# A change to a kernel

A Trainium2 kernel in raw Bass. Each change is traced through the code before it is run; then its result is given, and at the end why.

## The inputs

From the reference program:

~~~python
D_MODEL = 2048
BATCH = 1
SEQ = 512
DEPTH = 1
DEC_BATCH = 8
DEC_SEQ = 1
PAST_LEN = 4096
PAGE_SIZE = 128
MIX_WIDTH = D_MODEL
W_LRU = MIX_WIDTH // 2
LRU_HEADS = 8
LRU_HD = W_LRU // LRU_HEADS
CONV_W = 4
LRU_C = 8.0
W_POOL = MIX_WIDTH - W_LRU
POOL_WINDOWS = (2, 4, 8, 16)
POOL_GROUPS = len(POOL_WINDOWS)
POOL_GD = W_POOL // POOL_GROUPS
POOL_BUF = max(POOL_WINDOWS) - 1
D_FF = 4 * D_MODEL
EPS = 1e-6
kernel_name = "hymba_rglru_pool_decode_step"
_drawn_inputs = setup_inputs
def setup_inputs(seed: int = 0) -> dict:
    key = jax.random.key(seed)
    ks = jax.random.split(key, 24)
    f32 = jnp.float32
    nrm = lambda k, s, sc: jax.random.normal(k, s, f32) * sc
    a0 = jax.random.uniform(ks[10], (DEPTH, W_LRU), f32, 0.9, 0.999)
    base = a0 ** (1.0 / LRU_C)
    lru_lambda = jnp.log(base) - jnp.log1p(-base)
    return {
        "x_prompt": nrm(ks[0], (BATCH, SEQ, D_MODEL), 1.0),
        "x_sample": nrm(ks[1], (DEC_BATCH, DEC_SEQ, D_MODEL), 1.0),
        "state_lru_h": nrm(ks[2], (DEPTH, DEC_BATCH, W_LRU), 0.5),
        "state_conv": nrm(ks[3], (DEPTH, DEC_BATCH, CONV_W - 1, W_LRU), 1.0),
        "state_pool": nrm(ks[4], (DEPTH, DEC_BATCH, POOL_BUF, W_POOL), 1.0),
        "norm_mix_g": 1.0 + nrm(ks[5], (DEPTH, D_MODEL), 0.02),
        "w_in": nrm(ks[6], (DEPTH, D_MODEL, 2 * W_LRU + W_POOL), D_MODEL ** -0.5),
        "conv_w": nrm(ks[7], (DEPTH, CONV_W, W_LRU), CONV_W ** -0.5),
        "conv_b": nrm(ks[8], (DEPTH, W_LRU), 0.01),
        "w_rg_a": nrm(ks[9], (DEPTH, LRU_HEADS, LRU_HD, LRU_HD), LRU_HD ** -0.5),
        "b_rg_a": nrm(ks[11], (DEPTH, W_LRU), 0.01),
        "w_rg_x": nrm(ks[12], (DEPTH, LRU_HEADS, LRU_HD, LRU_HD), LRU_HD ** -0.5),
        "b_rg_x": nrm(ks[13], (DEPTH, W_LRU), 0.01),
        "lru_lambda": lru_lambda,
        "w_pool": nrm(ks[14], (DEPTH, POOL_GROUPS, POOL_GD, POOL_GD), POOL_GD ** -0.5),
        "pool_scale": 0.5 + nrm(ks[15], (DEPTH, W_POOL), 0.05),
        "w_out": nrm(ks[16], (DEPTH, MIX_WIDTH, D_MODEL), MIX_WIDTH ** -0.5),
        "norm_mlp_g": 1.0 + nrm(ks[17], (DEPTH, D_MODEL), 0.02),
        "w_up": nrm(ks[18], (DEPTH, D_MODEL, D_FF), D_MODEL ** -0.5),
        "w_down": nrm(ks[19], (DEPTH, D_FF, D_MODEL), D_FF ** -0.5),
        "norm_final_g": 1.0 + nrm(ks[20], (D_MODEL,), 0.02),
    }
def setup_inputs(seed=0):
    import zlib
    import numpy as np
    out = dict(_drawn_inputs(seed))
    spreads = {}
    factors = {'b_rg_a': 23.486, 'b_rg_x': 8.0, 'norm_mlp_g': 3.25, 'norm_final_g': 8.248}
    for name, (base, spread) in spreads.items():
        noise = np.random.default_rng([zlib.crc32(name.encode()), seed]).standard_normal(out[name].shape)
        drawn = base * np.exp(spread * noise) if base else spread * noise
        out[name] = __import__('jax').numpy.asarray(drawn.astype(out[name].dtype))
    for name, factor in factors.items():
        out[name] = (out[name] * factor).astype(out[name].dtype)
    return out
~~~

## The kernel

This version passes the check below. Parts that the changes do not touch are left out, as marked.

~~~python
from contextlib import ExitStack
import concourse.bass as bass
from concourse import mybir
F32 = mybir.dt.float32
F32R = mybir.dt.float32r
ALU = mybir.AluOpType
ACT = mybir.ActivationFunctionType
AX_X = mybir.AxisListType.X
P = 128
D = 2048
KC = D // P
PROMPT = 512
SAMPLES = 8
TOK = PROMPT + SAMPLES
HALF = TOK // 2
W_LRU = 1024
HEADS = W_LRU // P
CONV_W = 4
WINDOWS = (2, 4, 8, 16)
POOL_BUF = 15
GROUPS = 4
EPS = 1e-6
UNIT = 2 * 256
RING = 4
PAIR_UNITS = 8
IN_PAIRS, OUT_PAIRS = 12, 8
HALF_COLS = PROMPT // 2
FF = 8192
KP = KC // 2
UP_PAIRS = FF // 256
# ... lines 31 to 37 stand in the diff
PRODUCT_BANK = (BANK_A, BANK_B, BANK_A, BANK_C, BANK_B, BANK_D, BANK_C)
WARM = 14 * (512,) + 24 * (128,)
# ... lines 40 to 46 stand in the diff
FIRST_FINAL, LAST, LAST_N = len(SEGMENTS) - OUT_PAIRS, len(SEGMENTS) - 1, FINALS[-1]
FIRST_USE, LAST_USE = {}, {}
for _s, (_n, _first, _end) in enumerate(SEGMENTS):
    assert 0 < _end - _first <= WINDOW
    for _kp in range(_first, _end):
        FIRST_USE.setdefault(_kp, _s)
        LAST_USE[_kp] = _s
UP_Q = PRODUCTS * UP_PAIRS
# ... lines 55 to 67 left out
SENT = {}
for _m in range(UP_PAIRS):
    SENT[_m] = SENT.get(_m - 2, 0) + 16 * (3 if in_odd_place(_m) else 2)
# ... lines 71 to 77 stand in the diff
AUX_AT = W_AT + 3 * RING * UNIT * 4
LAST_AT = AUX_AT + 3 * UNIT * 4
ARENA = max(LAST_AT + (1 + SAMPLES + 3 + SAMPLES + POOL_BUF + SAMPLES) * HEADS * 4, AUX_AT + 4 * 2 * 256 * 4)
FORM_SET = FORMS * HALF * 4
PAIR_BYTES = 2 * TOK * 4
STAGE_AT = 6 * 2 * FORM_SET
FREE_Y = 2 * FORM_SET
ROWS_BYTES = KP * 256 * 4
D_ROWS, SHORT_ROWS = WINDOW * 256 * 4, 2 * 256 * 4
D_SLOT = 2 * WINDOW * P * 4
# ... lines 88 to 94 left out
ROWS_OF = {}
# ... lines 96 to 98 left out
    ROWS_OF[_name] = _at
# ... lines 100 to 106 left out
        self.eng, self.sem, self.count, self.shift = eng, sem, 0, 0
# ... lines 108 to 117 left out
        self.shift, self.count = self.saved, self.base + turns * self.per_turn
def build(nc, x_prompt, x_sample, state_lru_h, state_conv, state_pool, norm_mix_g, w_in, conv_w, conv_b,
# ... lines 120 to 122 left out
    with ExitStack() as ctx:
        def sb(name, shape, dt=F32):
            return ctx.enter_context(nc.sbuf_tensor(name, shape, dt))
        def sem(name):
            return ctx.enter_context(nc.semaphore(name))
        sb("arena", [P, ARENA // 4])
        arena_at = nc.sbuf_base - ARENA
        def at_byte(name, offset, shape, dt=F32):
            return nc.alloc_sbuf_tensor_at(name, shape, dt, offset=arena_at + offset)
# ... lines 132 to 139 left out
        aux_raw = at_byte("aux_raw", AUX_AT, [P, UNIT])
# ... lines 141 to 148 left out
        sets = [at_byte(f"forms{o}", o * 2 * FORM_SET, [P, 2, FORMS, HALF], F32R) for o in range(6)]
# ... lines 150 to 158 left out
        slot_at = (Y_LOW_AT + FREE_Y, Y_LOW_AT + FREE_Y + 2 * KP * P * 4, W_AT + 2 * KP * 256 * 4)
        u_high = [at_byte(f"u_high{b}", at, [P, KP, P], F32R) for b, at in enumerate(slot_at)]
        u_low = [at_byte(f"u_low{b}", at + KP * P * 4, [P, KP, P], F32R) for b, at in enumerate(slot_at)]
        parts = at_byte("product_parts", STAGE_AT + 2 * PAIR_BYTES, [P, 4, HALF])
        p1_copy, p5_copy, p57, u2 = (parts[:, n] for n in range(4))
        f_out = [at_byte(f"f_out{b}", STAGE_AT + b * PAIR_BYTES, [P, 4, HALF]) for b in range(2)]
        even_sums = at_byte("even_sums", AUX_AT + KP * P * 4, [P, 3, HALF])
        odd_sums = at_byte("odd_sums", Y_HIGH_AT + FREE_Y + 2 * ROWS_BYTES, [P, 2, HALF])
# ... lines 167 to 173 stand in the diff
        d_even += [at_byte(f"d_even{b}", at, [P, 2, 256]) for b, at in ((2, AUX_AT), (3, AUX_AT + 2 * SHORT_ROWS))]
        d_odd += [at_byte(f"d_odd{b}", at, [P, 2, 256]) for b, at in
                  ((2, AUX_AT + SHORT_ROWS), (3, AUX_AT + 3 * SHORT_ROWS))]
# ... lines 177 to 185 stand in the diff
        ones = sb("ones", [P, P])
        vec = sb("vec", [P, P])
        half_bias = sb("half_bias", [P, 2 * HEADS])
        lru_c = sb("lru_c", [P, 2, HEADS])
        tiny = sb("tiny", [P, 4, HEADS])
        xs_t = sb("xs_t", [P, P])
        xs_rows = sb("xs_rows", [P, P])
# ... lines 193 to 197 left out
        ps = ctx.enter_context(nc.psum_tensor("ps", [P, 8, 512], F32))
        flat = area[:].rearrange("p k t -> p (k t)")
        x_rows = flat[:, 0:4 * D].rearrange("p (t d) -> p t d", t=4)
        STATE_CHUNKS = 3 + SAMPLES
        state_rows = flat[:, 0:STATE_CHUNKS * P].rearrange("p (n f) -> p n f", n=STATE_CHUNKS)
        at = [0]
# ... lines 204 to 213 left out
        at[0] = 0
        pool_in, sum_a, sum_b = work(PEXT), work(PEXT), work(PEXT)
        pooled, head_fix = work(TOK), work(POOL_BUF)
        sample_squares = aux_raw[:].rearrange("p (a t) -> p a t", a=4)
        samples_y, samples_out = xs_rows, xs_t
        x_t_dram = nc.dram_tensor("x_t_spill", (KC, P, PROMPT), F32).ap()
        sums_dram = nc.dram_tensor("sums_spill", (OUT_PAIRS, P, 4, HALF), F32).ap()
# ... lines 221 to 227 stand in the diff
        hi_ready, lo_ready, unit_used = sem("hi_ready"), sem("lo_ready"), sem("unit_used")
# ... lines 229 to 245 left out
                                                       sem("pool_mm"))
# ... lines 247 to 252 stand in the diff
        rows_in = [[sem(f"{which}_rows_in{b}") for b in range(2)] for which in ("even", "odd")]
        t_ready = {r: sem(f"t_ready{r}") for r in (1, 3, 5, 6)}
        u_hi, u_lo, u_used = sem("u_hi"), sem("u_lo"), sem("u_used")
        p1_copied, p5_copied, p57_ready, u2_ready = sem("p1_copied"), sem("p5_copied"), sem("p57_ready"), sem("u2_ready")
        c11_ready, c_ready, f_relu, f_ready = sem("c11_ready"), sem("c_ready"), sem("f_relu"), sem("f_ready")
        f_out_sent = [sem(f"f_out_sent{b}") for b in range(2)]
# ... lines 259 to 267 stand in the diff
        last_added = sem("last_added")
        halves_scaled, half_total, half_mean, half_root, half_rstd = (
            sem("halves_scaled"), sem("half_total"), sem("half_mean"), sem("half_root"), sem("half_rstd"))
        states_stored = sem("states_stored")
# ... lines 272 to 289 left out
        def blocks_at(q):
# ... lines 291 to 293 left out
            else:
                seg = (q - UP_Q) // PRODUCTS
                first, end = SEGMENTS[seg][1:]
# ... lines 297 to 301 left out
        def slot_of(q):
            if q < UP_Q:
                return u_high[q % SLOTS][:], u_low[q % SLOTS][:]
            first, end = SEGMENTS[(q - UP_Q) // PRODUCTS][1:]
            return d_high[q % SLOTS][:, 0:end - first, :], d_low[q % SLOTS][:, 0:end - first, :]
        def halves(v):
            return v.rearrange("p (a t) -> p a t", a=2)
        def column(name, c, step=None):
            return vec[:, bass.ds(ROWS_OF[name] + c, 1)]
        w_in_v = w_in[0].rearrange("(k p) e -> p k e", p=P)
# ... lines 312 to 317 stand in the diff
            return slot if slot < HEADS else HEADS + 2 * pool_group((slot - HEADS) // 2) + slot % 2
        block = ctx.enter_context(nc.Block())
        @block.sync
        def _(sp):
# ... lines 322 to 338 stand in the diff
                    sp.wait_ge(lo_ready, 8 * n + (j - 3))
                    sp.sem_inc(loads, 1)
                sp.dma_start(raw[:, j % RING, :].rearrange("p (k e) -> p k e", k=2), src).then_inc(raw_in[j % RING], 16)
            def load_heads(i):
                sp.dma_start(aux_raw[:, 0:256].rearrange("p (h e) -> p h e", h=2),
                             w_rg_a[0, bass.ds(2 * i, 2)].rearrange("h p e -> p h e")).then_inc(aux_in, 16)
                sp.dma_start(aux_raw[:, 256:512].rearrange("p (h e) -> p h e", h=2),
# ... lines 346 to 348 left out
            def heads_turn(i, first):
                for j in range(RING + 2 if first else 0, PAIR_UNITS):
                    load_x_unit(i, j)
                if first:
                    sp.wait_ge(small_t, 1)
# ... lines 354 to 395 left out
            for seg, (n, first, end) in enumerate(SEGMENTS):
                for i, rows in enumerate((d_even, d_odd)):
# ... lines 398 to 401 left out
                    elif seg == 2:
                        sp.wait_ge(u_used, UP_Q)
                    elif seg == 3:
                        sp.wait_ge(u_lo, first_q(2))
                    else:
                        sp.wait_ge(u_lo, first_q(seg - 2) + (4 if i == 0 else 7))
                    sp.dma_start(rows[rows_set(seg)][:, 0:end - first, :],
                                 w_down_v[:, i, first:end, 256 * n:256 * n + 256]).then_inc(d_rows_in[i][seg % 4], 16)
            for m, (c, t) in enumerate(OUT_TILES):
                sp.wait_ge(y_even if m % 2 == 0 else y_odd, m // 2 + 1)
                sp.dma_start(y_prompt[0, t * P:(t + 1) * P, c * 512:(c + 1) * 512], y_rows[:, m, :]).then_inc(y_stored, 16)
            sp.wait_ge(y_even, 9)
            sp.dma_start(y_sample.rearrange("b s (c f) -> (b s c) f", f=P), samples_out[:]).then_inc(y_stored, 16)
            sp.wait_ge(y_stored, 16 * 17)
        @block.gpsimd
        def _(pool):
            pool.memset(ident[:], 0.0).then_inc(ident_ready, 1)
# ... lines 419 to 426 stand in the diff
                if k == STATE_CHUNKS + 1:
# ... lines 428 to 431 left out
                    pool.dma_start(state_rows[0:96, 1:3, :],
# ... lines 433 to 438 stand in the diff
            for s in spilled:
                pool.wait_ge(s, 16 * 4)
            def load_x2(o):
                pool.dma_start(x2[o % 2][:, :, 0:PROMPT],
                               x_t_dram[2 * o:2 * o + 2].rearrange("k p t -> p k t")).then_inc(x_back[o % 2], 16)
# ... lines 444 to 446 left out
            rows = aux_raw[:].rearrange("p (n f) -> p n f", n=4)
            pool.dma_start(lru_prompt[0, 0, :].rearrange("(c f) -> c f", f=P), rows[0:8, 0, :]).then_inc(states_stored, 16)
            pool.dma_start(lru_sample[0].rearrange("b (c f) -> (b c) f", f=P), rows[8:72, 0, :]).then_inc(states_stored, 16)
            pool.dma_start(conv_prompt[0, 0].rearrange("k (c f) -> (k c) f", f=P), rows[0:24, 1, :]).then_inc(states_stored, 16)
            for b in range(SAMPLES):
                pool.dma_start(conv_sample[0, b, 2, :].rearrange("(c f) -> c f", f=P),
                               rows[24 + 8 * b:32 + 8 * b, 1, :]).then_inc(states_stored, 16)
            pool.dma_start(pool_prompt[0, 0].rearrange("k (c f) -> (k c) f", f=P), rows[0:120, 2, :]).then_inc(states_stored, 16)
            for b in range(SAMPLES):
                pool.dma_start(pool_sample[0, b, POOL_BUF - 1, :].rearrange("(c f) -> c f", f=P),
                               rows[8 * b:8 * b + 8, 3, :]).then_inc(states_stored, 16)
            for o in range(OUT_PAIRS):
                pool.wait_ge(pair_evac, 5 + o)
                pool.dma_start(sums_dram[o], x2[o % 2][:].rearrange("p k (a t) -> p (k a) t", a=2)).then_inc(x2_out[o % 2], 16)
                if o < OUT_PAIRS - 2:
                    pool.wait_ge(blocks_ready, 2 * o + 2)
# ... lines 463 to 485 stand in the diff
                pool.dma_start(parts_dram[m, :, 0], f_high).then_inc(split_sent, 16)
                pool.dma_start(to[:, 0:4, :], f_out[m % 2][:]).then_inc(f_out_sent[m % 2], 16)
                if not in_odd_place(m):
                    pool.dma_start(to[:, 4:FORMS, :], (end_sums if m == UP_PAIRS - 1 else even_sums)[:]).then_inc(f_out_sent[m % 2], 16)
                else:
                    pool.dma_start(to[:, 4:6, :], odd_sums[:]).then_inc(f_out_sent[m % 2], 16)
# ... lines 492 to 510 stand in the diff
                    if SENT_FOR[kp] == seg:
                        load_forms(kp)
# ... lines 513 to 519 stand in the diff
                    pool.wait_ge(u_used, first_q(FIRST_FINAL))
                else:
                    pool.wait_ge(f_out_sent[0], SENT[UP_PAIRS - 2])
                    pool.wait_ge(f_out_sent[1], SENT[UP_PAIRS - 1])
                pool.dma_start(x3[n][:].rearrange("p k (a t) -> p (k a) t", a=2), sums_dram[n]).then_inc(x3_in[i], 16)
            pool.wait_ge(states_stored, 16 * (6 + 2 * SAMPLES))
        @block.tensor
        def _(pe):
            def unit(n, j, buf, high, low):
# ... lines 529 to 531 left out
                for kk in range(2):
                    k = 2 * j + kk
                    first, last = k == 0, k == KC - 1
                    for t in range(2):
                        wh, wl = (w[:, s, kk, t * P:(t + 1) * P] for w in (w_high, w_low))
# ... lines 537 to 542 left out
                        for a in range(2):
                            out = ps[:, 4 * buf + 2 * t + a, 0:HALF]
                            mm = pe.matmul(out, wl, high[:, k, a * HALF:(a + 1) * HALF], start=False, stop=last)
                mm.then_inc(unit_used, 1)
            def split_product(banks, w_col, terms, done):
                for a in range(2):
                    out = ps[:, banks + a, 0:HALF]
                    for m, (slot, col) in enumerate(terms):
                        wh, wl = aux_high[:, col:col + P], aux_low[:, col:col + P]
                        xh = y_high[:, bass.ds(slot, 1), a * HALF:(a + 1) * HALF]
                        xl = y_low[:, bass.ds(slot, 1), a * HALF:(a + 1) * HALF]
                        pe.matmul(out, wh, xh, start=(m == 0), stop=False)
                        pe.matmul(out, wh, xl, start=False, stop=False)
                        mm = pe.matmul(out, wl, xh, start=False, stop=(m == len(terms) - 1))
# ... lines 557 to 568 left out
            def pool_product(n):
# ... lines 570 to 573 left out
                slots = (HEADS + 2 * n, HEADS + 2 * n + 1)
                for t in range(2):
# ... lines 576 to 582 stand in the diff
                for t in range(4):
# ... lines 584 to 595 stand in the diff
            pe.wait_ge(xs_lo, 1)
            for j in range(PAIR_UNITS):
                if 1 <= j < PAIR_UNITS - 1:
                    turn_x(2 * j + 2)
                    turn_x(2 * j + 3)
                if j == PAIR_UNITS - 1:
                    pe.wait_ge(x_staged, KC)
# ... lines 603 to 611 left out
                    for b in range(SAMPLES):
                        mm = pe.transpose(ps[:, 5 + b // 4, 120 * (b % 4):120 * (b % 4) + 120], state_rows[0:120, 3 + b, :],
# ... lines 614 to 661 left out
            for m, (rows, last) in enumerate(((72, lru_last[:]), (88, conv_last[:]), (120, pool_last[:, 0:POOL_BUF, :]),
                                              (64, pool_last[:, POOL_BUF:POOL_BUF + SAMPLES, :]))):
                pe.transpose(ps[0:rows, 4 + m, 0:P], last.rearrange("p j c -> p (j c)"), ident[:]).then_inc(last_t, 1)
# ... lines 665 to 672 left out
            def product(m, r):
                q = PRODUCTS * m + (LAST_ORDER.index(r) if m == ALL_M - 1 else r)
                form, bank_at = PRODUCT_FORM[r], 4 * (m % 2) + PRODUCT_BANK[r]
                out = ps[:, bank_at, 0:HALF]
                wh, wl = slot_of(q)
                tiles = [(s_high[k], s_low[k]) for k in range(KP)]
                if m >= UP_PAIRS:
# ... lines 680 to 689 stand in the diff
                if m >= 2 and r == 5:
# ... lines 691 to 693 left out
                if r == 4:
# ... lines 695 to 708 stand in the diff
            for n in WARM:
                x = s_high[0][:, S3:S3 + (2 if n > HALF else 1), 0:min(n, PROMPT // 2)]
                pe.matmul(ps[:, BANK_D, 0:n], s_high[0][:, A11, 0:P], x, start=True, stop=True)
            for m in range(UP_PAIRS):
                if m == 1:
                    pe.wait_ge(mean_ready, 2)
                for r in range(PRODUCTS):
                    product(m, r)
                    if m == 0 and r == 2:
                        pe.wait_ge(sq_summed, OUT_PAIRS)
                        pe.wait_ge(pair_evac, 12)
                        for a in range(2):
                            for t in range(2):
                                mm = pe.matmul(ps[:, 4 + a, 0:HALF], ones[:], scratch[:, 2 + t, a * HALF:(a + 1) * HALF],
                                               start=(t == 0), stop=(t == 1))
                        mm.then_inc(total_ready, 1)
# ... lines 725 to 729 left out
            def totals(half, col, tiles):
                for t in (2 * half, 2 * half + 1):
                    for a in range(2):
                        mm = pe.matmul(ps[:, 0, col + t:col + t + 1], scratch[:, tiles + a, t * P:(t + 1) * P], ones[:, 0:1],
                                       start=(a == 0), stop=(a == 1))
                return mm
            def turn_back(m):
# ... lines 737 to 746 left out
                for f in range(4):
                    mm = pe.transpose(ps[:, OUT_BANKS[m % 7], f * P:(f + 1) * P], x3[2 * c + f // 2][:, f % 2, t * P:(t + 1) * P],
# ... lines 749 to 771 left out
            pe.transpose(ps[:, 0, P:2 * P], samples_y[:], ident[:]).then_inc(y_t, 1)
# ... lines 773 to 778 stand in the diff
                    act.wait_ge(unit_used, 8 * n + (j - 3))
                act.activation(w_high[:, j % RING].rearrange("p k e -> p (k e)"), raw[:, j % RING, :],
                               ACT.Copy).then_inc(hi_ready, 1)
            def convert_aux(m, landed, user, used):
                act.wait_ge(aux_in, landed)
                if user is not None:
                    act.wait_ge(user, used)
                act.activation(aux_high[:], aux_raw[:], ACT.Copy).then_inc(aux_hi, 1)
            def root(m):
                act.wait_ge(mean_ready, m)
# ... lines 789 to 795 stand in the diff
                                   accum_out=sq_parts[:, t, b:b + 1]).then_inc(sumsq_ready, 1)
# ... lines 797 to 926 left out
            def weights_high(q):
# ... lines 928 to 930 left out
                else:
                    act.wait_ge(u_used, q - SLOTS + 1)
# ... lines 933 to 940 left out
            def f_free(m):
                seg = m - UP_PAIRS
# ... lines 943 to 949 stand in the diff
                    act.wait_ge(f_out_sent[m % 2], SENT[m - 2])
                else:
                    act.wait_ge(x2_out[m], 16 * (OUT_PAIRS // 2))
                    act.wait_ge(out_sq, OUT_PAIRS - 1 + m)
                    act.wait_ge(blocks_ready, 2 * (OUT_PAIRS - 1 + m))
            def up_copies(q):
                m, r = divmod(q, PRODUCTS)
                if r == 3:
                    act.wait_ge(u_used, PRODUCTS * m + 1)
# ... lines 959 to 1010 left out
            def last_square(tile, half):
                at = slice(half * HALF, (half + 1) * HALF)
                act.activation(scratch[:, tile, at], x3[LAST_N][:, tile, at], ACT.Square).then_inc(out_sq, 1)
            def last_scale(half):
                act.wait_ge(out_sq, 2 * OUT_PAIRS + 1 + 2 * half)
                at = slice(half * HALF, (half + 1) * HALF)
# ... lines 1017 to 1024 left out
            def y_tile(m):
                act.wait_ge(half_rstd, 1 + OUT_TILES[m][1] // 2)
                act.wait_ge(y_t, m + 1)
                act.activation(y_rows[:, m, :], ps[:, OUT_BANKS[m % 7], :], ACT.Copy,
                               scale=r_final[:, 3, OUT_TILES[m][1]:OUT_TILES[m][1] + 1]).then_inc(y_even, 1)
# ... lines 1030 to 1075 left out
        def _(dve):
# ... lines 1077 to 1221 left out
            def softplus(part):
                lam = vec[:, ROWS_OF["lam"]:ROWS_OF["lam"] + HEADS]
# ... lines 1224 to 1261 left out
            lam = vec[:, ROWS_OF["lam"]:ROWS_OF["lam"] + HEADS]
            b_a = ROWS_OF["b_a"]
# ... lines 1264 to 1333 left out
            def pool_steps(n, j):
# ... lines 1335 to 1337 left out
                if j == 3:
# ... lines 1339 to 1357 left out
                    src, dst, other, width = pool_in, sum_a, sum_b, 1
                    while width < w:
# ... lines 1360 to 1362 left out
                        src, dst, other, width = dst, other, dst, 2 * width
# ... lines 1364 to 1437 left out
            for n in range(OUT_PAIRS):
                for j in range(PAIR_UNITS):
# ... lines 1440 to 1449 left out
                    if n == 1 and j == 2:
                        dve.wait_ge(last_t, 4)
                        for m, rows in enumerate((72, 88, 120, 64)):
                            dve.tensor_copy(aux_raw[0:rows, m * P:(m + 1) * P], ps[0:rows, 4 + m, 0:P]).then_inc(last_copied, 1)
# ... lines 1454 to 1461 left out
            def block_sums(m, r):
                q = PRODUCTS * m
                b11, b12, b21, b22, sum_at = blocks_at(q)
                if m < UP_PAIRS:
                    landed, count = (rows_in[0][m % 2], rows_in[1][m % 2]), 16 * (m // 2 + 1)
                else:
                    seg = m - UP_PAIRS
# ... lines 1469 to 1474 stand in the diff
                        dve.wait_ge(u_hi, q - 1)
                        dve.wait_ge(u_lo, q - 1)
                    dve.tensor_tensor(sum_at, b12, b11, ALU.subtract).then_inc(t_ready[1], 1)
                if r == 3:
                    dve.wait_ge(landed[1], count)
                    dve.wait_ge(t_ready[1], m + 1)
                    dve.tensor_tensor(b12, b22, b12, ALU.subtract).then_inc(t_ready[3], 1)
                if r == 5:
                    dve.wait_ge(t_ready[3], m + 1)
                    dve.wait_ge(u_hi, q + 2)
                    dve.wait_ge(u_lo, q + 2)
# ... lines 1486 to 1491 left out
            def weights_low(q):
# ... lines 1493 to 1496 left out
                high, low = slot_of(q)
                dve.tensor_tensor(low, weights_of(q), high.bitcast(F32), ALU.subtract).then_inc(u_lo, 1)
            def up_sums(q):
                m, r = divmod(q, PRODUCTS)
                if r == 6 and m < ALL_M - 1:
                    dve.wait_ge(p5_copied, m + 1)
                    dve.wait_ge(u_used, PRODUCTS * m + 4)
# ... lines 1504 to 1506 left out
                if r == 1:
                    dve.wait_ge(p1_copied, m)
                    dve.wait_ge(u_used, PRODUCTS * m - 1)
# ... lines 1510 to 1512 left out
                if r == 2:
                    c = m - 1
                    seg = c - UP_PAIRS
                    dve.wait_ge(u_used, PRODUCTS * m)
                    dve.wait_ge(u2_ready, m)
# ... lines 1518 to 1524 stand in the diff
                        dve.wait_ge(x2_out[c], 16 * (OUT_PAIRS // 2))
# ... lines 1526 to 1571 left out
            def split_low(m):
                dve.wait_ge(f_summed, m + 1)
                for n, (part, first, end) in enumerate(split_parts(m)):
                    dve.wait_ge(split_hi, split_count(m) + n + 1)
                    if end == FORMS:
                        settle()
                    ins = dve.tensor_tensor(part.bitcast(F32R), part, f_high[:, first:end, :], ALU.subtract)
                    if end < FORMS:
                        step(ins)
# ... lines 1581 to 1587 stand in the diff
            def final(i):
                if i == 0:
# ... lines 1590 to 1595 left out
            def final_half(half):
                at = slice(half * HALF, (half + 1) * HALF)
                dve.wait_ge(out_sq, 2 * OUT_PAIRS - 1)
                dve.wait_ge(final_sq, OUT_PAIRS - 2)
                dve.tensor_tensor(scratch[:, 2:4, at], scratch[:, 2:4, at], scratch[:, 0:2, at], ALU.add).then_inc(final_sq, 1)
# ... lines 1601 to 1650 left out
            def y_tile(m):
                dve.wait_ge(half_rstd, 1 + OUT_TILES[m][1] // 2)
                dve.wait_ge(y_t, m + 1)
                dve.tensor_scalar(y_rows[:, m, :], ps[:, OUT_BANKS[m % 7], :],
                                  r_final[:, 3, OUT_TILES[m][1]:OUT_TILES[m][1] + 1], None, ALU.mult).then_inc(y_odd, 1)
# ... lines 1656 to 1674 left out
            dve.wait_ge(states_stored, 16 * (6 + 2 * SAMPLES))
# ... lines 1676 to 1684 left out
            dve.wait_ge(u_used, ALL_Q)
            dve.tensor_tensor(x[:, 1, :], ps[:, bank_of + BANK_C, 0:HALF], x[:, 1, :], ALU.add).then_inc(x3_ready, 1)
            dve.wait_ge(x3_ready, OUT_PAIRS)
            dve.tensor_tensor(by_sample[2], tails[0], tails[0], ALU.mult).then_inc(samples_sq, 1)
# ... lines 1689 to 1698 stand in the diff
        "w_down", "norm_final_g"]
_OUTS = [(1, 512, 2048), (8, 1, 2048), (1, 1, 1024), (1, 1, 3, 1024), (1, 1, 15, 1024), (1, 8, 1024), (1, 8, 3, 1024),
# ... lines 1701 to 1712 left out
    for i, shape in enumerate(_OUTS):
# ... lines 1714 to 1717 left out
~~~

## The check

Each version is built for the chip and then run in the instruction-level simulator with its race detector on. The run must end, and the outputs must be finite and agree with the reference within bounds. A version can fail by a data race, a semaphore race, a deadlock, NaN or inf, wrong values, a read of memory that it has not written, or a refusal by the build. The simulator fills memory that was never written with NaN and refuses most reads of bytes that still belong to an earlier tile.

## Change 1, to the kernel above

~~~diff
--- before.py
+++ after.py
@@ -31,7 +31,7 @@
 DOWN_KP = FF // 256
 PRODUCTS, FORMS = 7, 7
 SLOTS, WINDOW, D_SETS = 3, 6, 8
-PIECES = ((0, 3), (3, FORMS))
+PIECES, PIECES_1 = ((0, 3), (3, FORMS)), ((0, 3), (4, 5), (5, FORMS), (3, 4))
 A11, S3, A12, A22, S1, S2, S4 = range(FORMS)
 PRODUCT_FORM = (A11, S1, A12, S3, S4, S2, A22)
 BANK_A, BANK_C, BANK_B, BANK_D = range(4)
@@ -40,7 +40,7 @@
 PRODUCT_OPENS = (True, True, False, True, False, True, False)
 IN_ORDER, LAST_ORDER = tuple(range(PRODUCTS)), (0, 1, 2, 4, 5, 3, 6)
 CUTS = ((0, 6, 12, 18, 24, 28, 32), (0, 6, 12, 18, 22, 26, 32), (0, 2, 8, 14, 20, 26, 32), (0, 2, 8, 14, 20, 26, 32),
-        (0, 3, 9, 15, 21, 26, 32), (0, 4, 10, 16, 22, 26, 32), (0, 4, 10, 16, 22, 26, 32), (0, 5, 11, 17, 23, 27, 32))
+        (0, 3, 9, 15, 21, 26, 32), (0, 3, 9, 15, 21, 26, 32), (0, 4, 10, 16, 22, 26, 32), (0, 5, 11, 17, 23, 27, 32))
 ROUNDS = 4 * ((2, 3, 4, 5, 6, 7, 0, 1),) + ((2, 3, 4, 5, 6, 1, 7, 0), (7, 6, 2, 3, 0, 4, 5, 1))
 SEGMENTS = [(n, CUTS[n][g], CUTS[n][g + 1]) for g, order in enumerate(ROUNDS) for n in order]
 FINALS = ROUNDS[-1]
@@ -71,7 +71,7 @@
 GROUP_ORDER = sorted(range(4), key=lambda c: max(FINALS.index(2 * c), FINALS.index(2 * c + 1)))
 GROUP_READY = [max(FINALS.index(2 * c), FINALS.index(2 * c + 1)) + 1 for c in GROUP_ORDER]
 OUT_TILES = [(c, 2 * half + t) for half in range(2) for c in GROUP_ORDER for t in range(2)]
-OUT_BANKS, LATE_TOTALS = (1, 2, 3, 4, 6, 7, 5), 3
+OUT_BANKS, LATE_TOTALS = (1, 2, 3, 4, 6, 7, 5), 5
 HALF_COLUMNS = ((0, 2), (2, 5))
 H_HIGH_AT, H_LOW_AT, WORK_AT, Y_HIGH_AT, Y_LOW_AT = (n * KC * TOK * 4 for n in range(5))
 W_AT = 5 * KC * TOK * 4
@@ -167,7 +167,7 @@
         odd_sum = at_byte("odd_sum", Y_LOW_AT + FREE_Y + 2 * ROWS_BYTES, [P, HALF])
         end_sums = at_byte("end_sums", STAGE_AT, [P, 3, HALF])
         f_forms = [at_byte(f"f_forms{b}", at, [P, 2, FORMS, HALF], F32R) for b, at in ((0, Y_HIGH_AT + FREE_Y), (1, W_AT))]
-        f_forms += sets[1:] + [at_byte("f_forms7", Y_HIGH_AT, [P, 2, FORMS, HALF], F32R)]
+        f_forms = [f_forms[0], sets[1], f_forms[1]] + sets[2:] + [at_byte("f_forms7", Y_HIGH_AT, [P, 2, FORMS, HALF], F32R)]
         d_sum = at_byte("d_sum", Y_HIGH_AT + 2 * FREE_Y, [P, WINDOW, P])
         d_even = [at_byte(f"d_even{b}", at, [P, WINDOW, 256]) for b, at in enumerate((0, AUX_AT))]
         d_odd = [at_byte(f"d_odd{b}", at, [P, WINDOW, 256]) for b, at in enumerate((D_ROWS, Y_LOW_AT))]
@@ -177,9 +177,9 @@
         d_high = [at_byte(f"d_high{b}", at, [P, WINDOW, P], F32R) for b, at in enumerate(slot_at)]
         d_low = [at_byte(f"d_low{b}", at + D_SLOT // 2, [P, WINDOW, P], F32R) for b, at in enumerate(slot_at)]
         part_out = [at_byte(f"part_out{b}", Y_LOW_AT + D_ROWS + b * PAIR_BYTES, [P, 4, HALF]) for b in range(2)]
-        x3_at = [slot_at[1] + D_SLOT] + [at + b * PAIR_BYTES for at in (Y_HIGH_AT + FREE_Y, W_AT) for b in range(3)] + [STAGE_AT]
+        x3_at = [slot_at[1] + D_SLOT] + [at + b * PAIR_BYTES for at in (Y_HIGH_AT + FREE_Y, 2 * FORM_SET) for b in range(3)] + [STAGE_AT]
         x3 = {n: at_byte(f"x3_{n}", at, [P, 2, TOK]) for n, at in zip(FINALS, x3_at)}
-        y_rows = at_byte("y_rows", 2 * FORM_SET, [P, 16, PROMPT])
+        y_rows = at_byte("y_rows", 4 * FORM_SET, [P, 16, PROMPT])
         rstd = sb("rstd", [P, TOK])
         scratch = sb("scratch", [P, 4, TOK])
         ident = sb("ident", [P, P])
@@ -221,7 +221,9 @@
         parts_dram = nc.dram_tensor("f_parts_spill", (DOWN_KP, P, 2, FORMS, HALF), F32).ap()
         f_high = scratch[:].rearrange("p k (a t) -> p (k a) t", a=2)[:, 0:FORMS, :]
         vectors_in, xs_in, states_in = sem("vectors_in"), sem("xs_in"), sem("states_in")
-        x_in = [sem(f"x_in{b}") for b in range(4)]
+        x_in = [None] + [sem(f"x_in{b}") for b in range(1, 4)]
+        x_first = [sem(f"x_first{n}") for n in range(2)]
+        vectors_pool = sem("vectors_pool")
         raw_in = [sem(f"raw_in{s}") for s in range(RING)]
         loads = sem("loads")
         aux_in, aux_hi, aux_lo = sem("aux_in"), sem("aux_hi"), sem("aux_lo")
@@ -247,6 +249,8 @@
         last_ready, last_t, last_copied = sem("last_ready"), sem("last_t"), sem("last_copied")
         x_back = [sem(f"x_back{b}") for b in range(2)]
         x2_out = [sem(f"x2_out{b}") for b in range(2)]
+        def sums_sent(count):
+            return 16 * (OUT_PAIRS // 2 + count)
         pair_evac = sem("pair_evac")
         blocks_ready, sums_ready, out_sq, sq_summed = sem("blocks_ready"), sem("sums_ready"), sem("out_sq"), sem("sq_summed")
         s_hi, s_lo = sem("s_hi"), sem("s_lo")
@@ -259,9 +263,11 @@
         f_sq, r2_ready = sem("f_sq"), sem("r2_ready")
         d_rows_in = [[sem(f"d_{which}_in{b}") for b in range(4)] for which in ("even", "odd")]
         f_summed, split_hi, split_sent = sem("f_summed"), sem("split_hi"), sem("split_sent")
-        forms_in = [[sem(f"forms_in{kp}_{piece}") for piece in range(len(PIECES))] for kp in range(D_SETS)]
-        sums_sent = [sem(f"sums_sent{b}") for b in range(2)]
-        x3_in, x3_ready = [sem(f"x3_in{i}") for i in range(OUT_PAIRS)], sem("x3_ready")
+        forms_in = [[sem(f"forms_in{kp}_{piece}") for piece in range(len(PIECES_1 if kp == 1 else PIECES))]
+                    for kp in range(D_SETS)]
+        x3_in, x3_ready = x_back + [sem(f"x3_in{i}") for i in range(2, OUT_PAIRS)], sem("x3_ready")
+        def x3_landed(i):
+            return 16 * (OUT_PAIRS // 2 + 1) if i < 2 else 16
         final_sq, final_scaled = sem("final_sq"), sem("final_scaled")
         y_t, y_even, y_odd = sem("y_t"), sem("y_even"), sem("y_odd")
         y_stored, samples_sq, samples_ready = sem("y_stored"), sem("samples_sq"), sem("samples_ready")
@@ -312,6 +318,11 @@
         w_out_v = w_out[0].rearrange("(k p) e -> p k e", p=P)
         w_up_v = w_up[0].rearrange("(u i p) e -> p i u e", p=P, i=2)
         w_down_v = w_down[0].rearrange("(u i p) e -> p i u e", p=P, i=2)
+        def small_rows(name):
+            a = ROWS_OF[name]
+            return aux_raw[a:a + {"conv_w": CONV_W * HEADS, "g_mix": KC, "g_mlp": KC, "g_final": KC}.get(name, HEADS), 0:P]
+        def by_tile(v):
+            return v.rearrange("(c f) -> c f", f=P)
         def pool_group(n):
             return len(WINDOWS) - 1 - n
         def y_row(slot):
@@ -322,17 +333,13 @@
             def load_x(b):
                 sp.dma_start(x_rows[:, :, b * 512:(b + 1) * 512],
                              x_prompt[0, :, b * 512:(b + 1) * 512].rearrange("(t p) d -> p t d", p=P)).then_inc(x_in[b], 16)
-            load_x(0)
-            for name, src in (("g_mix", norm_mix_g[0]), ("g_mlp", norm_mlp_g[0]), ("g_final", norm_final_g),
-                              ("conv_b", conv_b[0]), ("b_a", b_rg_a[0]), ("b_x", b_rg_x[0]),
-                              ("lam", lru_lambda[0]), ("pool_scale", pool_scale[0])):
-                rows = src.rearrange("(c f) -> c f", f=P)
-                a = ROWS_OF[name]
-                sp.dma_start(aux_raw[a:a + rows.shape[0], 0:P], rows).then_inc(vectors_in, 16)
-            a = ROWS_OF["conv_w"]
-            sp.dma_start(aux_raw[a:a + CONV_W * HEADS, 0:P],
-                         conv_w[0].rearrange("k (c f) -> (k c) f", f=P)).then_inc(vectors_in, 16)
-            sp.dma_start(xs_rows[:], x_sample.rearrange("b s (c f) -> (b s c) f", f=P)).then_inc(xs_in, 16)
+            def load_x_first(n):
+                sp.dma_start(x_rows[:, :, n * 256:(n + 1) * 256],
+                             x_prompt[0, :, n * 256:(n + 1) * 256].rearrange("(t p) d -> p t d", p=P)).then_inc(x_first[n], 16)
+            load_x_first(0)
+            for name, src in (("b_a", b_rg_a[0]), ("b_x", b_rg_x[0]), ("lam", lru_lambda[0])):
+                sp.dma_start(small_rows(name), by_tile(src)).then_inc(vectors_in, 16)
+            load_x_first(1)
             def load(n, j, src, first=False):
                 if not first:
                     sp.wait_ge(hi_ready, 8 * n + (j - 3))
@@ -419,8 +426,8 @@
             pool.wait_ge(ident_ready, 1)
             pool.affine_select(out=ident[:], in_=ident[:], compare_op=ALU.not_equal, fill=1.0, base=0,
                                pattern=[[-1, P]], channel_multiplier=1).then_inc(ident_ready, 1)
-            pool.dma_start(conv_sample[0, :, 0:2, :], state_conv[0, :, 1:3, :]).then_inc(states_stored, 16)
-            pool.dma_start(pool_sample[0, :, 0:POOL_BUF - 1, :], state_pool[0, :, 1:POOL_BUF, :]).then_inc(states_stored, 16)
+            pool.dma_start(small_rows("conv_b"), by_tile(conv_b[0])).then_inc(vectors_pool, 16)
+            pool.dma_start(small_rows("pool_scale"), by_tile(pool_scale[0])).then_inc(vectors_pool, 16)
             for k in range(KC):
                 pool.wait_ge(x_staged, k + 1)
                 pool.dma_start(x_t_dram[k], scratch[:, k % 4, 0:PROMPT]).then_inc(spilled[k % 4], 16)
@@ -433,6 +440,8 @@
                                    state_conv[0].rearrange("(t b) k (c f) -> (b k c) t f", t=2, f=P)).then_inc(states_in, 16)
                     pool.dma_start(state_rows[0:120, 3:11, :],
                                    state_pool[0].rearrange("b k (c f) -> (k c) b f", f=P)).then_inc(states_in, 16)
+            pool.dma_start(conv_sample[0, :, 0:2, :], state_conv[0, :, 1:3, :]).then_inc(states_stored, 16)
+            pool.dma_start(pool_sample[0, :, 0:POOL_BUF - 1, :], state_pool[0, :, 1:POOL_BUF, :]).then_inc(states_stored, 16)
             pool.wait_ge(pooled_lo, 4)
             pool.wait_ge(pooled_hi, 4)
             pool.wait_ge(last_ready, 1)
@@ -463,23 +472,28 @@
                     pool.wait_ge(out_sq, o + 1)
                     pool.wait_ge(x2_out[o % 2], 16 * (o // 2 + 1))
                     load_x2(o + 2)
-            def load_forms(kp, pieces=range(len(PIECES))):
+            def load_piece(kp, piece):
+                first, end = (PIECES_1 if kp == 1 else PIECES)[piece]
+                pool.dma_start(f_forms[kp % D_SETS][:, :, first:end, :].bitcast(F32),
+                               parts_dram[kp, :, :, first:end, :]).then_inc(forms_in[kp % D_SETS][piece], 16)
+            def load_forms(kp):
+                pool.wait_ge(split_sent, 16 * (kp + 1))
+                pool.wait_ge(f_out_sent[kp % 2], SENT[kp])
                 if kp == 0:
                     pool.wait_ge(u_lo, UP_Q - PRODUCTS)
                 elif kp == 1:
-                    pool.wait_ge(u_lo, UP_Q)
-                elif kp < D_SETS and 1 not in pieces:
                     pool.wait_ge(u_used, UP_Q - 3)
-                elif kp < D_SETS:
+                else:
                     pool.wait_ge(u_used, UP_Q)
                 if kp >= 4:
                     pool.wait_ge(u_used, first_q(SENT_FOR[kp] + 1))
-                pool.wait_ge(split_sent, 16 * (kp + 1))
-                pool.wait_ge(f_out_sent[kp % 2], SENT[kp])
-                for piece in pieces:
-                    first, end = PIECES[piece]
-                    pool.dma_start(f_forms[kp % D_SETS][:, :, first:end, :].bitcast(F32),
-                                   parts_dram[kp, :, :, first:end, :]).then_inc(forms_in[kp % D_SETS][piece], 16)
+                load_piece(kp, 0)
+                load_piece(kp, 1)
+                if kp == 1:
+                    pool.wait_ge(u_used, UP_Q - 1)
+                    load_piece(kp, 2)
+                    pool.wait_ge(u_used, UP_Q)
+                    load_piece(kp, 3)
             def send_f(m):
                 pool.wait_ge(f_ready, m + 1)
                 to = parts_dram[m, :, 1]
@@ -492,19 +506,18 @@
                     pool.dma_start(to[:, 6, :], odd_sum[:]).then_inc(f_out_sent[m % 2], 16)
             for m in range(UP_PAIRS - 2):
                 send_f(m)
-            load_forms(0)
-            load_forms(2, (0,))
-            load_forms(1)
-            load_forms(2, (1,))
-            load_forms(3)
-            send_f(UP_PAIRS - 2)
+            for kp in range(3):
+                load_forms(kp)
             def send_sums(seg):
                 pool.wait_ge(c_ready, UP_PAIRS + seg + 1)
                 pool.wait_ge(c11_ready, UP_PAIRS + seg + 1)
                 pool.dma_start(sums_dram[SEGMENTS[seg][0]].rearrange("p r t -> p (r t)"),
                                part_out[seg % 2][:].rearrange("p r t -> p (r t)"),
-                               accum_op=ALU.add).then_inc(sums_sent[seg % 2], 16)
+                               accum_op=ALU.add).then_inc(x2_out[seg % 2], 16)
             for seg in range(FIRST_FINAL):
+                if seg == 1:
+                    send_f(UP_PAIRS - 2)
+                    load_forms(3)
                 if seg == SUMS_SEG:
                     send_f(UP_PAIRS - 1)
                 for kp in range(4, DOWN_KP):
@@ -513,7 +526,7 @@
                 send_sums(seg)
             for i, n in enumerate(FINALS):
                 before = max(seg for seg in range(FIRST_FINAL) if SEGMENTS[seg][0] == n)
-                pool.wait_ge(sums_sent[before % 2], 16 * (before // 2 + 1))
+                pool.wait_ge(x2_out[before % 2], sums_sent(before // 2 + 1))
                 if i == 0:
                     pool.wait_ge(u_lo, first_q(2))
                 elif i < OUT_PAIRS - 1:
@@ -576,7 +589,9 @@
                     split_product(4 * (n % 2) + 2 * t, None, [(slots[k], k * 256 + t * P) for k in range(2)],
                                   pool_mm if t == 1 else None)
             def turn_x(k):
-                if k % 4 == 0:
+                if k < 4 and k % 2 == 0:
+                    pe.wait_ge(x_first[k // 2], 16)
+                elif k % 4 == 0:
                     pe.wait_ge(x_in[k // 4], 16)
                 if k >= 3:
                     pe.wait_ge(x_staged, k - 2)
@@ -584,12 +599,14 @@
                     mm = pe.transpose(ps[:, 4 + k % 3, t * P:(t + 1) * P], x_rows[:, t, k * P:(k + 1) * P], ident[:])
                 mm.then_inc(x_t, 1)
             pe.wait_ge(ident_ready, 2)
-            for k in range(3):
+            for k in range(2):
                 turn_x(k)
-            pe.wait_ge(vectors_in, 16 * 9)
+            pe.wait_ge(vectors_pool, 16 * 2)
+            pe.wait_ge(vectors_in, 16 * 7)
             pe.transpose(ps[:, 3, 0:VECTORS], aux_raw[0:VECTORS, 0:P], ident[0:VECTORS, 0:VECTORS]).then_inc(small_t, 1)
             pe.wait_ge(xs_in, 16)
             pe.transpose(ps[:, 3, P:2 * P], xs_rows[:], ident[:]).then_inc(small_t, 1)
+            turn_x(2)
             turn_x(3)
             pe.wait_ge(small_copied, 2)
             pe.wait_ge(xs_hi, 1)
@@ -680,10 +697,9 @@
                     _, first, end = SEGMENTS[m - UP_PAIRS]
                     tiles = [(v[:, 0], v[:, 1]) for v in (f_forms[kp % D_SETS] for kp in range(first, end))]
                     for kp in range(first, end):
-                        if FIRST_USE[kp] == m - UP_PAIRS and r < 2:
-                            pe.wait_ge(forms_in[kp % D_SETS][r], 16 * (kp // D_SETS + 1))
+                        if FIRST_USE[kp] == m - UP_PAIRS and r in ((0, 1, 4, 6) if kp == 1 else (0, 1)):
+                            pe.wait_ge(forms_in[kp % D_SETS][(0, 1, 4, 6).index(r)], 16 * (kp // D_SETS + 1))
                 pe.wait_ge(u_hi, q + 1)
-                pe.wait_ge(u_lo, q + 1)
                 if m >= 2 and r == 0:
                     pe.wait_ge(c11_ready, m - 1)
                     pe.wait_ge(c_ready, m - 1)
@@ -695,14 +711,18 @@
                     pe.wait_ge(p5_copied, m + 1)
                 if r == 6:
                     pe.wait_ge(p57_ready, m + 1)
-                for k, (high, low) in enumerate(tiles):
-                    if m == 0 and r == 0:
+                steps = [(kind, k) for kind in range(3) for k in range(len(tiles))]
+                if q == 0 or 1 <= m < UP_PAIRS:
+                    steps = [(kind, k) for k in range(len(tiles)) for kind in range(3)]
+                for at, (kind, k) in enumerate(steps):
+                    if q == 0 and kind == 0:
                         pe.wait_ge(s_hi, 2 * k + 2)
                         pe.wait_ge(s_lo, 2 * k + 2)
-                    xh, xl, last = high[:, form, :], low[:, form, :], k == len(tiles) - 1
-                    pe.matmul(out, wh[:, k, :], xh, start=(PRODUCT_OPENS[r] and k == 0), stop=False, skip_group_check=True)
-                    pe.matmul(out, wh[:, k, :], xl, start=False, stop=False, skip_group_check=True)
-                    mm = pe.matmul(out, wl[:, k, :], xh, start=False, stop=last, skip_group_check=True)
+                    if kind == 2 and k == 0:
+                        pe.wait_ge(u_lo, q + 1)
+                    w, x = wl if kind == 2 else wh, tiles[k][1 if kind == 1 else 0]
+                    mm = pe.matmul(out, w[:, k, :], x[:, form, :], start=(PRODUCT_OPENS[r] and at == 0), stop=at == len(steps) - 1,
+                                   skip_group_check=True)
                 mm.then_inc(u_used, 1)
             pe.wait_ge(pair_evac, 11)
             pe.wait_ge(s_hi, 2)
@@ -773,6 +793,11 @@
         @block.scalar
         def _(act):
             order = Order(act, act_order)
+            act.dma_start(small_rows("g_mix"), by_tile(norm_mix_g[0])).then_inc(vectors_in, 16)
+            act.dma_start(small_rows("conv_w"), conv_w[0].rearrange("k (c f) -> (k c) f", f=P)).then_inc(vectors_in, 16)
+            act.dma_start(xs_rows[:], x_sample.rearrange("b s (c f) -> (b s c) f", f=P)).then_inc(xs_in, 16)
+            act.dma_start(small_rows("g_mlp"), by_tile(norm_mlp_g[0])).then_inc(vectors_in, 16)
+            act.dma_start(small_rows("g_final"), by_tile(norm_final_g)).then_inc(vectors_in, 16)
             def convert(n, j, first=False):
                 act.wait_ge(raw_in[j % RING], 32 * n + 16 * (j // RING + 1))
                 if not first:
@@ -789,7 +814,8 @@
                 act.activation(scratch[:, 1, :], scratch[:, 0, :], ACT.Sqrt).then_inc(root_ready, 1)
             def squares(j):
                 b = j // 2
-                act.wait_ge(x_in[b], 16)
+                for landed in x_first if b == 0 else x_in[b:b + 1]:
+                    act.wait_ge(landed, 16)
                 for t in (2 * (j % 2), 2 * (j % 2) + 1):
                     act.wait_ge(sumsq_ready, 4 * b + t + 1)
                     act.activation(ps[:, 7, :], x_rows[:, t, b * 512:(b + 1) * 512], ACT.Square,
@@ -943,7 +969,7 @@
                 if seg >= FIRST_FINAL + 2:
                     act.wait_ge(x3_ready, seg - FIRST_FINAL - 1)
                 elif seg >= 2:
-                    act.wait_ge(sums_sent[seg % 2], 16 * (seg // 2))
+                    act.wait_ge(x2_out[seg % 2], sums_sent(seg // 2))
                 elif m >= UP_PAIRS:
                     act.wait_ge(u_used, UP_Q)
                 elif m >= 2:
@@ -1469,6 +1495,8 @@
                     landed, count = (d_rows_in[0][seg % 4], d_rows_in[1][seg % 4]), 16 * (seg // 4 + 1)
                 if r == 1:
                     dve.wait_ge(landed[0], count)
+                    if m == UP_PAIRS + 4:
+                        dve.wait_ge(f_out_sent[0], SENT[UP_PAIRS - 2])
                     if m == 0:
                         dve.wait_ge(states_stored, 16 * (6 + 2 * SAMPLES))
                     else:
@@ -1518,7 +1546,7 @@
                     if seg >= FIRST_FINAL + 2:
                         dve.wait_ge(x3_ready, seg - FIRST_FINAL - 1)
                     elif seg >= 2:
-                        dve.wait_ge(sums_sent[seg % 2], 16 * (seg // 2))
+                        dve.wait_ge(x2_out[seg % 2], sums_sent(seg // 2))
                     elif 2 <= c < UP_PAIRS:
                         dve.wait_ge(f_out_sent[c % 2], SENT[c - 2])
                     elif c < 2:
@@ -1581,7 +1609,7 @@
                 ins.then_inc(f_ready, 1)
             def pair_final(i):
                 seg, x = FIRST_FINAL + i, x3[FINALS[i]][:].rearrange("p k (a t) -> p (k a) t", a=2)
-                dve.wait_ge(x3_in[i], 16)
+                dve.wait_ge(x3_in[i], x3_landed(i))
                 dve.wait_ge(c_ready, UP_PAIRS + seg + 1)
                 dve.wait_ge(c11_ready, UP_PAIRS + seg + 1)
                 dve.tensor_tensor(x, part_out[seg % 2][:], x, ALU.add).then_inc(x3_ready, 1)
@@ -1689,10 +1717,10 @@
             dve.wait_ge(samples_sq, 3)
             dve.tensor_tensor(sample_squares[:, 0, :], sample_squares[:, 0, :], sample_squares[:, 2, :],
                               ALU.add).then_inc(samples_sq, 1)
-            y_tile(1)
-            y_tile(3)
+            for m in (1, 3, 5):
+                y_tile(m)
             half_norm(1)
-            for m in range(5, 16, 2):
+            for m in range(7, 16, 2):
                 y_tile(m)
 _INS = ["x_prompt", "x_sample", "state_lru_h", "state_conv", "state_pool", "norm_mix_g", "w_in", "conv_w", "conv_b",
         "w_rg_a", "b_rg_a", "w_rg_x", "b_rg_x", "lru_lambda", "w_pool", "pool_scale", "w_out", "norm_mlp_g", "w_up",
~~~

### Trace

1. The hunks in order.
 - `PIECES_1`: four pieces for kp 1.
 - `CUTS[5]`: segment windows.
 - `LATE_TOTALS` 3 to 5.
 - `f_forms`: entries 1 and 2 swapped.
 - `x3_at`, `y_rows`: new addresses.
 - `x_first`, `vectors_pool`: new semaphores.
 - `sums_sent`, `x3_in`: now counts on `x2_out` and `x_back`.
 - `small_rows`: vector loads spread over SP, ACT and Pool.
 - Two `states_stored` copies moved later.
 - `load_forms`, `send_f(30)`: new order and waits.
 - `turn_x`: new waits, and tile 2 later.
 - `product`: matmul order, and the `u_lo` wait moved.
 - `squares`, `f_free`, `block_sums`: waits.
 - DVE tail: tile 5 ahead of `half_norm(1)`.

2. Start loads. SP adds 3 to `vectors_in`, ACT adds `g_mix`, `conv_w`, `g_mlp`, `g_final`: 7, and `wait_ge(vectors_in, 16 * 7)` is the full total, so the order between queues is immaterial. Pool gives 2 and PE waits 32 on `vectors_pool`. All nine row groups are written before the transpose. Later writers of `aux_raw` wait `small_t`. Closed.

3. x tiles. `x_first[0]` brings columns 0..255 (k 0, 1), `x_first[1]` brings 256..511 (k 2, 3). `turn_x(0)` and `turn_x(2)` wait for them, k=4 waits `x_in[1]`. `squares` for b=0 waits both. Can `x_in[0] = None` be used? `load_x(0)` is gone; the remaining calls are left out. Tile 2 goes to bank 6, the small transposes to bank 3; no wait lies between them on a later tile.

4. `states_stored`: 2 + 1 + 1 + 1 + 8 + 1 + 8 = 22 = 6 + 16. Unchanged total.

5. Shared counts. `x2_out[b]` gets 4 increments from the out pairs, 64. The first `send_sums` gives 80, and `sums_sent(1)` = 16*5 = 80. Seg 2 waits 80, seg 3 waits 80 on the other, seg 39 waits 16*(4+19) = 368. Could the wait of 64 for c < 2 be met by a later sum? `send_sums(0)` waits `c_ready` 33 and `c11_ready` 33, long after it. `x_back[b]` reaches 64, then 80 by `x3_in[0]` or `[1]`, and `x3_landed` is 80 for i < 2. Closed.

6. Layout. FORM_SET = 7*260*4 = 7280. `sets[1]` is 14560..29120, `sets[2]` from 29120, `sets[3]` from 43680, `sets[4]` from 58240. kp 1 now goes to `sets[1]`, kp 2 to W_AT. W_AT holds rows of pair 31; kp 2 waits `u_used` UP_Q, and each product waits `u_lo` q+1 before finishing, so the rows have been converted.

7. kp 1 pieces against the reads of pair 31. Forms by product are 0, 4, 2, 1, 6, 5, 3. At UP_Q-3 products 0..3 are done, freeing 0, 4, 2, 1: pieces (0,3) and (4,5) are legal. At UP_Q-1 forms 6 and 5 are free: (5,7). At UP_Q form 3: (3,4). PE reads them in seg 0: r=0 waits piece 0, r=1 piece 1 (form 4), r=4 piece 2 (form 6, then 5), r=6 piece 3 (form 3). kp 9 uses only semaphores 0 and 1, reaching 32, as the wait asks. Closed.

8. Windows. Round 0: n=5 now takes 0..2, seg 3. kp 3 is first used at seg 4, last at seg 11 instead of 10. kp 11 shares its slot and is first needed at seg 14 (n=0, 6..11), which leaves room. kp 9 is last used at seg 19; kp 17 first at seg 22. kp 15 last at 27; kp 23 first at 30. kp 21 last at seg 35; kp 29 first at seg 40. Widths stay at most 6. The lines of `SENT_FOR` are left out; every slot has a gap of at least two segments.

9. `send_f(30)` is delayed until after `send_sums(0)`. What bytes does it still read? `odd_sums` is at Y_HIGH+30944. `d_sum` starts at Y_HIGH+29120 with 512 bytes per kp: segs 0..3 are at most 3 wide, ending 30656; seg 4 is 4 wide, ending 31168, an overlap. The new `wait_ge(f_out_sent[0], SENT[UP_PAIRS - 2])` at m = UP_PAIRS+4 stands before that write. The `CUTS` change is what keeps seg 3 clear.

10. Does delay of `send_f(30)` close a cycle? Pool needs `c_ready` 33. The split of pair 31 needs `split_sent` of pair 30. If ACT or DVE did that split before combining seg 0, they would hang. Pair 31 is sent only at `SUMS_SEG`, and `end_sums` on `f_out[0]` suits a split put off into the segments; the deciding lines are left out. In seg 4 DVE waits a send that needs only seg 0's combine, done by then. `load_forms(3)` at seg 1 precedes its first use at seg 4.

11. Ends. `x3` for i = 4..6 now lies at 14560..27040 in `sets[1]`, that is kp 25, last used before seg 40; Pool waits `u_used` first_q(40). `y_rows` is 29120..61888, clear of x3. It covers kp 27, 28, 29. The last segment is n=1, kp 28..31. Tiles 0..6 end at 43456, below 43680, so even an early one meets only kp 27. Tile 7 is DVE's, now after `half_norm(1)` and after `u_used` ALL_Q. No live form is hit.

12. `product`. Steps run high, cross, low over all k, or interleaved for q=0 and pairs 1..31. The first step carries `start` where `PRODUCT_OPENS[r]` is set, the last `stop`. `kind == 2 and k == 0` always precedes any read of `wl`. At q=0 each k still waits `s_hi` and `s_lo`. PSUM reuse rests on `c11_ready`, `c_ready`, `u2_ready`, `p1_copied`, `p5_copied`, `p57_ready`, which stay ahead of the first matmul. The moved `u_lo` wait was not the only guard of a bank. The Trainium skill's PSUM page lets one matmul with the first flag open a group and the rest add, which this order keeps.

13. Tail. DVE's `y_tile(5)` needs `y_t` 6. `OUT_BANKS` gives seven different banks, so six transposes need no evacuation. `LATE_TOTALS` 5 matches three odd tiles (1, 3, 5) as 3 matched two. PE's second totals need nothing from tile 5, so no cycle shows.

14. Weighing. No printed line leads to a failure. The riskiest access is the delayed read of `odd_sums`, closed by the new DVE wait at seg 4 and the narrower seg 3. What is left is a possible hang around the split of pair 31, on unprinted lines. The forecast is a pass.

Verdict before the run: it passes the check (chance of passing: 77 in 100).

### Result

The version passed the check. It also gave the right result on a Trainium2 chip.

## Why change 1 passed

A near version failed with a data race:

~~~text
RaceCondition: Single-core race (core 0)
WRITE(d_sum_96) without proper synchronization with prior op READ(odd_sums_90) that updates f_out_sent0 to 512, but this WRITE only waited on f_out_sent0 >= 480. The prior op is SDMA packets on SWDGE queue 0 (qPoolDynamic) engines 0,1,2,3,4,5,6,7,8,9,10,11,12,13,14,15 (#177 on engine 0).
Prior Instruction I-1206 :  PL DMACopy out=[dt.float32@f_parts_spill_set+13980460:[[3640, 128], [1, 520]]] in=[dt.float32@odd_sums_90_set:[[520, 128], [1, 520]]] queue=qPoolDynamic mode=Copy oob_is_err=True cce_op=AluOpType.bypass single_packet=False ant_dge_precooked=False  update:S[f_out_sent0]+=16
[cut]
~~~

From that version to this one:

~~~diff
--- before.py
+++ after.py
@@ -41,5 +41,5 @@
 IN_ORDER, LAST_ORDER = tuple(range(PRODUCTS)), (0, 1, 2, 4, 5, 3, 6)
 CUTS = ((0, 6, 12, 18, 24, 28, 32), (0, 6, 12, 18, 22, 26, 32), (0, 2, 8, 14, 20, 26, 32), (0, 2, 8, 14, 20, 26, 32),
-        (0, 3, 9, 15, 21, 26, 32), (0, 4, 10, 16, 22, 26, 32), (0, 4, 10, 16, 22, 26, 32), (0, 5, 11, 17, 23, 27, 32))
+        (0, 3, 9, 15, 21, 26, 32), (0, 3, 9, 15, 21, 26, 32), (0, 4, 10, 16, 22, 26, 32), (0, 5, 11, 17, 23, 27, 32))
 ROUNDS = 4 * ((2, 3, 4, 5, 6, 7, 0, 1),) + ((2, 3, 4, 5, 6, 1, 7, 0), (7, 6, 2, 3, 0, 4, 5, 1))
 SEGMENTS = [(n, CUTS[n][g], CUTS[n][g + 1]) for g, order in enumerate(ROUNDS) for n in order]
@@ -507,5 +507,5 @@
             for m in range(UP_PAIRS - 2):
                 send_f(m)
-            for kp in range(4):
+            for kp in range(3):
                 load_forms(kp)
             def send_sums(seg):
@@ -518,4 +518,5 @@
                 if seg == 1:
                     send_f(UP_PAIRS - 2)
+                    load_forms(3)
                 if seg == SUMS_SEG:
                     send_f(UP_PAIRS - 1)
@@ -1495,4 +1496,6 @@
                 if r == 1:
                     dve.wait_ge(landed[0], count)
+                    if m == UP_PAIRS + 4:
+                        dve.wait_ge(f_out_sent[0], SENT[UP_PAIRS - 2])
                     if m == 0:
                         dve.wait_ge(states_stored, 16 * (6 + 2 * SAMPLES))
~~~

The weakest place is the late read of `odd_sums`. `send_f(UP_PAIRS - 2)` now runs at seg 1, and by the offset in the message pair 30 is in an odd place: 13980460 = 30 × 465920 + 1820 + 1040. So its DMA still reads `odd_sums` after the segments begin.

By the code, `odd_sums` starts at Y_HIGH_AT + 30944. `d_sum` starts at Y_HIGH_AT + 29120 and takes 512 bytes per kp. Three kp end at 30656; four end at 31168 and overlap by 224 bytes.

The near version had `CUTS[5]` = (0, 4, ...), so seg 3 was four wide, and it had no wait for the send. The message says the write to `d_sum` waited only for `f_out_sent0 >= 480` while the read raises it to 512. The write is likely seg 3's; the message does not name the segment.

This version clears seg 3 by the first of two edits. `CUTS[5]` = (0, 3, ...) keeps segs 0 to 3 at most three wide. At seg 4, the first four-wide one, `dve.wait_ge(f_out_sent[0], SENT[UP_PAIRS - 2])` comes before the write. From 480 with three sends, that count is 528. In the kernel before the change the send stood ahead of the segment loop.

The rule is the message's, and the skill's DMA page agrees: only the full semaphore count means the DMA is done.

The trace in hindsight. Step 9 decided it: it found the overlap at four kp and both edits made for it. Step 11 is false at "The last segment is n=1, kp 28..31". `CUTS[1]` ends (26, 32), so seg 47 reads kp 26..31 and kp 27 is live there. The conclusion "No live form is hit" therefore lacked support for early tiles. For DVE's tiles the printed `dve.wait_ge(u_used, ALL_Q)` stands ahead of them; for ACT's, the PE transposes behind `y_t` likely follow the last product.

Steps 3, 8, 10 and 13 leaned on left-out lines (`load_x` calls, `SENT_FOR`, the split of pair 31, late totals), and step 6's "rows of pair 31" is a guess. The pass settles for the simulator the doubt in step 10 about a hang. The chip run gave the right result.

To carry over. When a DMA send is moved later past code that reuses nearby SBUF, work out in bytes which first loop trip reaches its source buffer, and check that this trip comes behind a wait that proves the send complete.
